# FFN gate/up projections recast with weights stationary, so the activations come out feature-major without PE transposes

A Trainium2 kernel in Tile, reviewed for correctness before it was run.

## The reference

~~~python
import jax, jax.numpy as jnp
from jax import lax
import numpy as np
D_MODEL = 1024
BATCH = 1
SEQ = 256
DEPTH = 1
MIX_WIDTH = D_MODEL
HEAD_DIM = 64
ATTN_WIDTH = MIX_WIDTH // 2
GMLP_WIDTH = MIX_WIDTH - ATTN_WIDTH
N_ATTN_HEADS = ATTN_WIDTH // HEAD_DIM
N_GMLP_HEADS = GMLP_WIDTH // HEAD_DIM
GMLP_HEAD_DIM = GMLP_WIDTH // N_GMLP_HEADS
IN_PROJ_WIDTH = 3 * ATTN_WIDTH + 2 * GMLP_WIDTH
MOBA_BLOCK = 256
MOBA_TOPK = 3
Q_CHUNK = 32
GMLP_CHUNK = 128
D_FF = 2816
ROPE_THETA = 10000.0
NORM_EPS = 1e-6
N_MOD = 9
NEG_INF = -1e30
kernel_name = "hymba_moba_gmlp_macaron_adaln"
def rmsnorm(x, g):
    xf = x.astype(jnp.float32)
    y = xf * lax.rsqrt(jnp.mean(xf * xf, axis=-1, keepdims=True) + NORM_EPS)
    return (y * g.astype(jnp.float32)).astype(x.dtype)
def layernorm(x, g, b):
    xf = x.astype(jnp.float32)
    mu = jnp.mean(xf, axis=-1, keepdims=True)
    var = jnp.mean(jnp.square(xf - mu), axis=-1, keepdims=True)
    y = (xf - mu) * lax.rsqrt(var + NORM_EPS)
    return (y * g.astype(jnp.float32) + b.astype(jnp.float32)).astype(x.dtype)
def modulate(x, shift, scale):
    return x * (1 + scale[:, None, :]) + shift[:, None, :]
def swiglu(x, w_gu, w_down):
    g, u = jnp.split(x @ w_gu, 2, axis=-1)
    return (jax.nn.silu(g) * u) @ w_down
def rope(x, pos):
    half = x.shape[-1] // 2
    inv_freq = ROPE_THETA ** (-jnp.arange(half, dtype=jnp.float32) / half)
    ang = pos[:, None] * inv_freq[None, :]
    cos = jnp.cos(ang)[None, :, None, :]
    sin = jnp.sin(ang)[None, :, None, :]
    xf = x.astype(jnp.float32)
    x1, x2 = xf[..., :half], xf[..., half:]
    return jnp.concatenate([x1 * cos - x2 * sin, x2 * cos + x1 * sin], axis=-1).astype(x.dtype)
def moba_attention(q, k, v):
    B, S, H, dh = q.shape
    n_blk = -(-S // MOBA_BLOCK)
    s_pad = n_blk * MOBA_BLOCK
    k_sel = min(MOBA_TOPK, n_blk)
    pad = ((0, 0), (0, s_pad - S), (0, 0), (0, 0))
    q, k, v = (jnp.pad(t, pad).transpose(0, 2, 1, 3) for t in (q, k, v))
    kb = k.reshape(B, H, n_blk, MOBA_BLOCK, dh)
    vb = v.reshape(B, H, n_blk, MOBA_BLOCK, dh)
    k_mean = jnp.mean(kb.astype(jnp.float32), axis=3)
    n_chunks = s_pad // Q_CHUNK
    q_chunks = q.reshape(B, H, n_chunks, Q_CHUNK, dh).transpose(2, 0, 1, 3, 4)
    scale = dh ** -0.5
    b_idx = jnp.arange(B)[:, None, None, None]
    h_idx = jnp.arange(H)[None, :, None, None]
    blk_ids = jnp.arange(n_blk)
    def one_chunk(args):
        qc, ci = args
        q_pos = ci * Q_CHUNK + jnp.arange(Q_CHUNK)
        own = q_pos[0] // MOBA_BLOCK
        gate = jnp.einsum('bhqd,bhnd->bhqn', qc.astype(jnp.float32), k_mean)
        gate = jnp.where(blk_ids < own, gate, NEG_INF)
        _, top_idx = lax.top_k(gate, k_sel)
        sel_valid = jnp.arange(k_sel) < own
        own_idx = jnp.broadcast_to(own, top_idx.shape[:-1] + (1,)).astype(top_idx.dtype)
        idx = jnp.concatenate([top_idx, own_idx], axis=-1)
        kg = kb[b_idx, h_idx, idx]
        vg = vb[b_idx, h_idx, idx]
        s = jnp.einsum('bhqd,bhqnkd->bhqnk', qc, kg).astype(jnp.float32) * scale
        key_pos = own * MOBA_BLOCK + jnp.arange(MOBA_BLOCK)
        own_mask = key_pos[None, :] <= q_pos[:, None]
        sel_mask = jnp.broadcast_to(sel_valid[None, :, None], (Q_CHUNK, k_sel, MOBA_BLOCK))
        mask = jnp.concatenate([sel_mask, own_mask[:, None, :]], axis=1)
        s = jnp.where(mask, s, NEG_INF)
        p = jax.nn.softmax(s.reshape(B, H, Q_CHUNK, -1), axis=-1).reshape(s.shape)
        return jnp.einsum('bhqnk,bhqnkd->bhqd', p.astype(vg.dtype), vg)
    out = lax.map(one_chunk, (q_chunks, jnp.arange(n_chunks)))
    out = out.transpose(1, 0, 3, 2, 4).reshape(B, s_pad, H, dh)[:, :S]
    return out.reshape(B, S, H * dh)
def gmlp_spatial_gating(u, v, ln_g, ln_b, w_s, b_s):
    B, S, _ = u.shape
    v = layernorm(v, ln_g, ln_b)
    n_c = S // GMLP_CHUNK
    causal = jnp.tril(jnp.ones((GMLP_CHUNK, GMLP_CHUNK), dtype=bool))
    w = jnp.where(causal[None], w_s, 0)
    vc = v.reshape(B, n_c, GMLP_CHUNK, N_GMLP_HEADS, GMLP_HEAD_DIM)
    mixed = jnp.einsum('hts,bnshd->bnthd', w, vc) + b_s.T[None, None, :, :, None]
    return u * mixed.reshape(B, S, GMLP_WIDTH)
def setup_inputs(seed: int = 0) -> dict:
    key = jax.random.key(seed)
    ks = jax.random.split(key, 20)
    f32 = jnp.float32
    nrm = lambda k, shape, s: jax.random.normal(k, shape, f32) * s
    L, D = DEPTH, D_MODEL
    return {
        "x": nrm(ks[0], (BATCH, SEQ, D), 1.0),
        "c": nrm(ks[1], (BATCH, D), 1.0),
        "w_ada": nrm(ks[2], (L, D, N_MOD * D), 0.5 * D ** -0.5),
        "b_ada": nrm(ks[3], (L, N_MOD * D), 0.01),
        "norm_ffn1": 1.0 + nrm(ks[4], (L, D), 0.01),
        "w_ffn1_gu": nrm(ks[5], (L, D, 2 * D_FF), D ** -0.5),
        "w_ffn1_down": nrm(ks[6], (L, D_FF, D), D_FF ** -0.5),
        "norm_mix": 1.0 + nrm(ks[7], (L, D), 0.01),
        "w_in": nrm(ks[8], (L, D, IN_PROJ_WIDTH), D ** -0.5),
        "gmlp_ln_g": 1.0 + nrm(ks[9], (L, GMLP_WIDTH), 0.01),
        "gmlp_ln_b": nrm(ks[10], (L, GMLP_WIDTH), 0.01),
        "gmlp_w_s": nrm(ks[11], (L, N_GMLP_HEADS, GMLP_CHUNK, GMLP_CHUNK), GMLP_CHUNK ** -0.5),
        "gmlp_b_s": 1.0 + nrm(ks[12], (L, N_GMLP_HEADS, GMLP_CHUNK), 0.01),
        "g_attn_out": 1.0 + nrm(ks[13], (L, ATTN_WIDTH), 0.01),
        "g_gmlp_out": 1.0 + nrm(ks[14], (L, GMLP_WIDTH), 0.01),
        "w_out": nrm(ks[15], (L, MIX_WIDTH, D), MIX_WIDTH ** -0.5),
        "norm_ffn2": 1.0 + nrm(ks[16], (L, D), 0.01),
        "w_ffn2_gu": nrm(ks[17], (L, D, 2 * D_FF), D ** -0.5),
        "w_ffn2_down": nrm(ks[18], (L, D_FF, D), D_FF ** -0.5),
        "norm_final": 1.0 + nrm(ks[19], (D,), 0.01),
    }
def reference(x, c, w_ada, b_ada, norm_ffn1, w_ffn1_gu, w_ffn1_down, norm_mix, w_in,
              gmlp_ln_g, gmlp_ln_b, gmlp_w_s, gmlp_b_s, g_attn_out, g_gmlp_out, w_out,
              norm_ffn2, w_ffn2_gu, w_ffn2_down, norm_final):
    B, S, D = x.shape
    pos = jnp.arange(S, dtype=jnp.float32)
    c_act = jax.nn.silu(c)
    h = x
    for l in range(DEPTH):
        mod = c_act @ w_ada[l] + b_ada[l]
        (sh1, sc1, gt1, sh2, sc2, gt2, sh3, sc3, gt3) = jnp.split(mod, N_MOD, axis=-1)
        y = modulate(rmsnorm(h, norm_ffn1[l]), sh1, sc1)
        h = h + 0.5 * gt1[:, None, :] * swiglu(y, w_ffn1_gu[l], w_ffn1_down[l])
        y = modulate(rmsnorm(h, norm_mix[l]), sh2, sc2)
        proj = y @ w_in[l]
        q, k, v, gu, gv = jnp.split(
            proj, np.cumsum([ATTN_WIDTH, ATTN_WIDTH, ATTN_WIDTH, GMLP_WIDTH]).tolist(), axis=-1)
        q = rope(q.reshape(B, S, N_ATTN_HEADS, HEAD_DIM), pos)
        k = rope(k.reshape(B, S, N_ATTN_HEADS, HEAD_DIM), pos)
        v = v.reshape(B, S, N_ATTN_HEADS, HEAD_DIM)
        attn_out = moba_attention(q, k, v)
        gmlp_out = gmlp_spatial_gating(jax.nn.gelu(gu), jax.nn.gelu(gv), gmlp_ln_g[l],
                                       gmlp_ln_b[l], gmlp_w_s[l], gmlp_b_s[l])
        merged = jnp.concatenate([rmsnorm(attn_out, g_attn_out[l]),
                                  rmsnorm(gmlp_out, g_gmlp_out[l])], axis=-1)
        h = h + gt2[:, None, :] * (merged @ w_out[l])
        y = modulate(rmsnorm(h, norm_ffn2[l]), sh3, sc3)
        h = h + 0.5 * gt3[:, None, :] * swiglu(y, w_ffn2_gu[l], w_ffn2_down[l])
    return rmsnorm(h, norm_final)
_first_inputs = setup_inputs
def setup_inputs(seed=0):
    import zlib
    import numpy as np
    out = dict(_first_inputs(seed))
    spreads = {}
    factors = {'b_ada': 4.248,
     'norm_ffn1': 8.0,
     'norm_mix': 8.0,
     'gmlp_ln_g': 8.0,
     'gmlp_ln_b': 8.0,
     'gmlp_b_s': 8.0,
     'g_attn_out': 8.0,
     'g_gmlp_out': 8.0,
     'norm_ffn2': 8.0,
     'norm_final': 5.68}
    for name, (base, spread) in spreads.items():
        noise = np.random.default_rng([zlib.crc32(name.encode()), seed]).standard_normal(out[name].shape)
        drawn = base * np.exp(spread * noise) if base else spread * noise
        out[name] = __import__('jax').numpy.asarray(drawn.astype(out[name].dtype))
    for name, factor in factors.items():
        out[name] = (out[name] * factor).astype(out[name].dtype)
    return out
_narrow_inputs = setup_inputs
def setup_inputs(seed=0):
    out = dict(_narrow_inputs(seed))
    wider = {'gmlp_ln_g': 12.0,
     'gmlp_ln_b': 12.0,
     'gmlp_b_s': 12.0,
     'g_attn_out': 12.0,
     'g_gmlp_out': 12.0,
     'norm_ffn2': 6.98,
     'norm_final': 6.66}
    for name, times in wider.items():
        mean = out[name].mean()
        out[name] = (mean + times * (out[name] - mean)).astype(out[name].dtype)
    return out
_drawn_inputs = setup_inputs
def setup_inputs(seed=0):
    import zlib
    import numpy as np
    out = dict(_drawn_inputs(seed))
    spreads = {}
    factors = {'gmlp_ln_g': 3.041, 'gmlp_ln_b': 2.921}
    for name, (base, spread) in spreads.items():
        noise = np.random.default_rng([zlib.crc32(name.encode()), seed]).standard_normal(out[name].shape)
        drawn = base * np.exp(spread * noise) if base else spread * noise
        out[name] = __import__('jax').numpy.asarray(drawn.astype(out[name].dtype))
    for name, factor in factors.items():
        out[name] = (out[name] * factor).astype(out[name].dtype)
    return out
~~~

## The kernel before

This version passed the check below.

Parts that the change does not touch are left out, as marked.

~~~python
from contextlib import ExitStack
import concourse.bass as bass
import concourse.tile as tile
from concourse import mybir
from concourse.masks import make_identity
from concourse._compat import with_exitstack
F32 = mybir.dt.float32
F32R = mybir.dt.float32r
AF = mybir.ActivationFunctionType
ALU = mybir.AluOpType
AX = mybir.AxisListType
P = 128
D = 1024
S = 256
NT = S // P
KT = D // P
FF = 2816
NB = FF // 256
NH = 8
DH = 64
EPS = 1e-6
NEG = -1e30
NFIRST = 4
FW = NFIRST * 256
UNITS = 22
WBUFS = 10
RBUFS = 8
HOLD = 3
AHEAD = 4
LEAD = 1
GAP = 3
DOWNS = {4: (0, 1), 5: (2, 3), 6: (4,), 7: (5,), 8: (6,), 9: (7,)}
FORDER = (2, 3, 0, 1)
OPEN = """
e.1.0 e.0.0 d.0.0 d.0.1 s.0.v e.1.1 e.0.1 d.1.0 s.1.v e.1.2 x.0.0.1.a b x.0.1.3.a a.1.0 x.1.0.1.a a.0.0 e.0.2 p p p p
p p p p p p p p p p p p p p p p p p t.0 x.1.1.3.a c.1.0 c.0.0 t.1 g.0.0.0.1.a d.1.1 t.2 G.0.0.0.1 y.0 t.3 p p p p p
q.1.v l.0 m.0.0.0.0 g.0.0.1.1.a m.0.0.0.1 q.0.a G.0.0.1.1 q.3.a q.2.v g.0.1.0.1.a m.0.0.1.0 d.2.0 g.0.1.1.1.a
G.0.1.0.1 m.0.0.1.1 G.0.1.1.1 m.0.1.0.0 a.1.1 e.1.3 m.0.1.0.1 g.1.0.0.1.a m.0.1.1.0 g.1.0.1.1.a a.0.1 e.0.3 m.0.1.1.1
c.1.1 c.0.1 d.2.1 G.1.0.0.1 y.1 z k l.1 G.1.0.1.1 m.1.0.0.0 g.1.1.0.1.a a.1.2 m.1.0.0.1 d.3.0 g.1.1.1.1.a m.1.0.1.0
G.1.1.0.1 g.2.0.0.2.a e.1.4 m.1.0.1.1 G.1.1.1.1 a.0.2 m.1.1.0.0 e.0.4 m.1.1.0.1 c.1.2 c.0.2 m.1.1.1.0 d.3.1 G.2.0.0.2
y.2 m.1.1.1.1 l.2 d.4.0 a.1.3 g.2.1.0.2.a m.2.0.0.0 m.2.0.0.1 G.2.1.0.2 e.1.5 g.3.0.0.2.a m.2.0.1.0 m.2.0.1.1 a.0.3
e.0.5 m.2.1.0.0 c.1.3 m.2.1.0.1 c.0.3 d.4.1 G.3.0.0.2 y.3 m.2.1.1.0 m.2.1.1.1 l.3 d.5.0 a.1.4 g.3.1.0.2.a m.3.0.0.0
m.3.0.0.1 G.3.1.0.2 e.1.6 m.3.0.1.0 g.4.0.0.2.a m.3.0.1.1 a.0.4 e.0.6 m.3.1.0.0 c.1.4 m.3.1.0.1 c.0.4 d.5.1 G.4.0.0.2
y.4 m.3.1.1.0 m.3.1.1.1 l.4 d.6.0 a.1.5 m.4.0.0.0 g.4.1.0.2.a m.4.0.0.1 G.4.1.0.2 e.1.7 m.4.0.1.0 g.5.0.0.2.a
m.4.0.1.1 a.0.5 e.0.7 m.4.1.0.0 c.1.5 m.4.1.0.1 c.0.5 d.6.1 G.5.0.0.2 y.5 m.4.1.1.0 m.4.1.1.1 l.5 d.7.0 a.1.6
m.5.0.0.0 g.5.1.0.2.a m.5.0.0.1 G.5.1.0.2 d.7.1 m.5.0.1.0 g.6.0.0.2.a m.5.0.1.1 a.0.6 m.5.1.0.0 c.1.6 m.5.1.0.1 c.0.6
G.6.0.0.2 y.6 m.5.1.1.0 m.5.1.1.1 l.6 a.1.7 m.6.0.0.0 g.6.1.0.2.a m.6.0.0.1 G.6.1.0.2 m.6.0.1.0 g.7.0.0.2.a m.6.0.1.1
a.0.7 m.6.1.0.0 g.7.1.0.2.a c.1.7 m.6.1.0.1 c.0.7 G.7.0.0.2 y.7 m.6.1.1.0 m.6.1.1.1 l.7 u G.7.1.0.2 m.7.0.0.0
m.7.0.0.1 w.0 w.1 m.7.0.1.0 m.7.0.1.1 A.0.0.0 A.0.0.1 A.0.1.0 A.0.1.1 w.2 m.7.1.0.0 m.7.1.0.1 A.1.0.0 A.1.0.1
m.7.1.1.0 m.7.1.1.1 A.1.1.0 A.1.1.1 w.3
"""
MIX = """
w D.0.8.0 T.10 f D.0.8.1 D.0.9.1 w D.0.9.0 D.0.10.0 w f f D.0.10.1 R.m.0.0 R.m.0.1 S.m.0 Z.m.0.0 D.1.8.0 D.1.8.1
D.1.9.1 f Z.m.0.1 Y.m.0.0 D.1.10.0 Y.m.0.1 D.1.10.1 D.1.9.0 P.0.k.0 P.0.q.3 R.m.1.1 P.0.q.2 R.m.1.0 P.0.q.0
S.m.1 f Z.m.1.0 w Z.m.1.1 P.0.q.1 w ro.0.0 Y.m.1.0 P.0.k.1 Y.m.1.1 P.0.k.3 w P.0.k.2 P.1.q.0 P.1.k.3 P.1.q.3
ro.1.0 P.1.q.2 w w tq.1.0 f w w P.1.k.0 tq.0.0 P.1.k.2 P.1.q.1 w w sc.0.1 sc.0.0 w ro.0.1 mx.0.1 f P.0.v.2 w
mx.0.0 P.1.k.1 w P.0.v.0 ex.0.0 P.0.v.3 P.0.v.1 P.1.v.3 tq.0.1 ro.1.1 f P.1.v.2 w w P.1.v.0 tq.1.1 vt.0 f
P.1.v.1 w sc.1.1 P.1.gv.2 sc.1.0 sc.1.3 mx.1.1 w w mx.1.3 sc.1.2 w mx.1.0 f mx.1.2 P.0.gv.3 P.0.gv.1 ex.0.1 vt.1
ex.1.0 pt.0.3 f pt.0.1 f ex.1.1 f w f P.1.gv.1 f ex.1.3 w ex.1.2 w P.0.gv.0 P.0.gv.2 gv.0 P.0.gu.1 P.1.gv.3
pv.0.3 gs.0 pt.0.2 P.1.gv.0 pv.0.1 gv.1 pt.0.0 gn.0 w gs.1 pv.0.2 pt.1.0 P.1.gu.0 P.0.gu.0 P.1.gu.2 pv.0.0 as.0
pt.1.1 pt.1.2 gn.1 P.1.gu.1 aq.0 P.0.gu.2 w f P.0.gu.3 pv.1.1 pt.1.3 gu.0 an.0 pv.1.0 f mt.0.0 P.1.gu.3 f pv.1.2
pv.1.3 f gu.1 f ga.0 ml.0.0 as.1 w aq.1 ga.1 gb.0 wo.0.1.0 gq.0 an.1 wo.0.1.1 gb.1 gq.1 wo.0.0.1 mt.0.1 gw.0 w f
mt.1.0 ml.1.0 gw.1 f w wo.0.0.0 w wo.0.3.0 f mt.1.1 wo.0.2.0 w wo.0.2.1 wo.0.3.1 ml.0.1 ml.1.1 f R.f.0.0 R.f.0.1
f S.f.0 f f Z.f.0.0 f wo.1.1.0 wo.1.3.0 wo.1.0.0 wo.1.2.0 Z.f.0.1 wo.1.3.1 Y.f.0.0 wo.1.2.1 Y.f.0.1 wo.1.0.1
wo.1.1.1 g.0.0.0 g.0.0.2 g.0.0.1 R.f.1.0 R.f.1.1 f S.f.1 Z.f.1.0 g.0.0.3 w w Z.f.1.1 f g.0.1.0 x.0.0 Y.f.1.0
Y.f.1.1 g.0.1.2 g.0.1.3 g.0.1.1 g.1.0.0 w x.0.1 w g.1.0.1 w g.1.0.2 w g.1.1.3 w g.1.0.3 g.1.1.0 x.1.0 w g.1.1.1
g.1.1.2 w x.1.1 w w w w
"""
class Paced:
    def __init__(self, engine, cost):
        self.engine, self.cost, self.t = engine, cost, 0.0
    def __getattr__(self, name):
        def issue(out, *args, **kw):
            self.t += self.cost(name, out, args)
            return getattr(self.engine, name)(out, *args, **kw)
        return issue
def _columns(ap):
# ... lines 78 to 88 left out
def tile_decoder_layer(ctx: ExitStack, tc, i, out):
    nc = tc.nc
    vec, ten = Paced(nc.vector, _vector_cost), Paced(nc.tensor, _tensor_cost)
    wp = ctx.enter_context(tc.tile_pool(name="wp", bufs=WBUFS))
    const = ctx.enter_context(tc.tile_pool(name="const", bufs=1))
    sm = ctx.enter_context(tc.tile_pool(name="sm", bufs=4))
    opening = ExitStack()
    op = opening.enter_context(tc.tile_pool(name="opening", bufs=4))
    ps_acc = ctx.enter_context(tc.tile_pool(name="ps_acc", bufs=4, space=bass.MemoryType.PSUM))
    ps_mm = ctx.enter_context(tc.tile_pool(name="ps_mm", bufs=2, space=bass.MemoryType.PSUM))
    ps_tr = ctx.enter_context(tc.tile_pool(name="ps_tr", bufs=2, space=bass.MemoryType.PSUM))
    def row_bcast(ap, n):
        return bass.AP(tensor=ap.tensor, offset=ap.offset, ap=[[0, P], [1, n]])
    def unit(name, shape, dtype=F32):
        return units[0].tile(shape, dtype, tag="u", name=name)
    units = []
    def open_units():
        opening.close()
        units.append(ctx.enter_context(tc.tile_pool(name="u2", bufs=UNITS)))
    def psa(name):
        return ps_acc.tile([P, 512], F32, tag="acc", name=name)
    def psm(name):
        return ps_mm.tile([P, 512], F32, tag="mm", name=name)
    def pst(name):
        return ps_tr.tile([P, 512], F32, tag="tr", name=name)
    def tsl(t):
        return slice(t * P, (t + 1) * P)
    def nsl(n):
        return slice(n * 512, (n + 1) * 512)
    c_one = const.tile([1, D], F32, name="c_one")
    cols = const.tile([P, 88], F32, name="cols")
    h = [const.tile([P, D], F32, name=f"h{t}") for t in range(NT)]
    nc.scalar.dma_start(cols, i["cols"])
    nc.sync.dma_start(c_one, i["c"])
    for t in range(NT):
        nc.sync.dma_start(h[t], i["x"][0, tsl(t), :])
    c_col, b_sh, b_sc, n_w = cols[:, 0:8], {}, {}, {}
    for x, comp in enumerate((0, 3, 6)):
# ... lines 127 to 130 left out
    ones = const.tile([1, P], F32, name="ones")
    vec.memset(ones, 1.0)
    mhalf = const.tile([P, 1], F32, name="mhalf")
    vec.memset(mhalf, -0.5)
    warm = const.tile([1, P], F32, name="warm")
    nc.scalar.activation(warm, ones, AF.Silu)
    c_row = const.tile([P, D], F32, name="c_row")
    for n in range(2):
        p = pst(f"pc{n}")
        ten.matmul(p, ones, c_one[:, nsl(n)], start=True, stop=True)
        nc.scalar.activation(c_row[:, nsl(n)], p, AF.Silu)
    ident = const.tile([P, P], F32, name="ident")
    make_identity(nc, ident)
    onesr = const.tile([P, P], F32R, name="onesr")
    vec.tensor_scalar(onesr, ident, 0.0, 1.0, op0=ALU.mult, op1=ALU.add)
    identr = const.tile([P, P], F32R, name="identr")
    vec.tensor_copy(identr, ident)
    maskr = const.tile([P, 2, P], F32R, name="maskr")
    def make_mask():
        mask = op.tile([P, P], F32, name="mask", bufs=1)
        nc.gpsimd.memset(mask, 0.0)
        nc.gpsimd.affine_select(out=mask, in_=mask, pattern=[[-1, P]], base=0,
                                channel_multiplier=1, compare_op=ALU.is_ge, fill=NEG)
        vec.tensor_scalar(maskr[:, 0, :], mask, 0.0, None, op0=ALU.mult)
        vec.tensor_copy(maskr[:, 1, :], mask)
    weights, fill = [], []
    ready, unused, live = {}, set(), set()
    keep, fill_at, auto = [0], [0.0], [False]
    def add_weight(key, srcs, shape, n=1024):
        def run():
            nm = "_".join(str(x) for x in key)
            raw = wp.tile([P, 1024], F32, tag="raw", name=f"raw_{nm}", bufs=RBUFS)
            wh = wp.tile([P, 1024], F32R, tag="wh", name=f"wh_{nm}")
            wl = wp.tile([P, 1024], F32R, tag="wl", name=f"wl_{nm}")
            for view, src in srcs(raw[:, :n]):
                nc.sync.dma_start(view, src)
            nc.scalar.activation(wh[:, :n], raw[:, :n], AF.Copy)
            vec.tensor_tensor(wl[:, :n], raw[:, :n], wh[:, :n].bitcast(F32), op=ALU.subtract)
            ready[key] = (shape(wh[:, :n]), shape(wl[:, :n]))
            unused.add(key)
            live.add(key)
        weights.append((key, run))
    def gu_item(tag, w, b, kq):
        def srcs(raw):
            yield raw, w[b, kq]
        add_weight((tag, b, kq), srcs, lambda t: t.rearrange("p (k n) -> p k n", k=2))
    def cols_item(tag, w, c, kq):
        def srcs(raw):
            yield raw, w[c, kq]
        add_weight((tag, kq), srcs, lambda t: t.rearrange("p (k n) -> p k n", k=2))
    def rows_item(tag, w, b, k):
        def srcs(raw):
# ... lines 183 to 186 left out
    GATES = (2, 5, 8)
    def ada_item(comp, k):
        def run():
            raw = wp.tile([P, 1024], F32, tag="raw", bufs=RBUFS, name=f"ada{comp}_{k}")
            if comp in GATES:
                if k == 0:
                    adaacc[comp] = const.tile([P, D], F32, tag="acc", name=f"acc{comp}", bufs=1)
                    nc.gpsimd.memset(adaacc[comp], 0.0)
                    nc.gpsimd.dma_start(adaacc[comp][0:1, :], i["b_ada"][0:1, comp * D:(comp + 1) * D])
                acc = adaacc[comp]
                nc.sync.dma_start(raw, i["w_gate"][GATES.index(comp), tsl(k), :])
                vec.scalar_tensor_tensor(acc, raw, c_col[:, k:k + 1], acc, op0=ALU.mult, op1=ALU.add)
            else:
                nc.sync.dma_start(raw, i["w_shsc"][COMPS.index(comp), tsl(k), :])
                ada_sum(comp, k, raw)
        fill.append((("ada", comp, k), run))
    def ada_sum(comp, k, raw):
        if comp not in adaacc:
            adaacc[comp] = sm.tile([P, KT], F32, tag="adasum", name=f"sum{comp}")
        vec.scalar_tensor_tensor(raw, raw, 1.0, c_row, op0=ALU.mult, op1=ALU.mult,
                                 accum_out=adaacc[comp][:, k:k + 1])
    COMPS = (0, 1, 3, 4, 6, 7)
    def ada_split(comp):
        def run():
            adahl[comp] = []
            for n in range(2):
                ah = unit(f"acch{comp}_{n}", [P, 512], F32R)
                al = unit(f"accl{comp}_{n}", [P, 512], F32R)
                nc.scalar.activation(ah, adaacc[comp][:, nsl(n)], AF.Copy)
                vec.tensor_tensor(al, adaacc[comp][:, nsl(n)], ah.bitcast(F32), op=ALU.subtract)
                adahl[comp].append((ah, al))
        fill.append((("adas", comp), run))
    def ada_row(comp, mul):
        def run():
            r = const.tile([P, D], F32, tag="adarow", name=f"ada_row{comp}", bufs=2)
            for n in range(2):
                ah, al = adahl[comp][n]
                p = pst(f"pada{comp}_{n}")
                ten.matmul(p, onesr, ah, start=True, stop=False)
                ten.matmul(p, onesr, al, start=False, stop=True)
                nc.scalar.activation(r[:, nsl(n)], p, AF.Copy, scale=mul)
            adarow[comp] = r
        fill.append((("adar", comp), run))
    adacol = {}
    def ada_col(comp, ks=slice(0, KT)):
        if comp not in adacol:
            adacol[comp] = sm.tile([P, KT], F32, tag="adacol", name=f"ada_col{comp}")
# ... lines 234 to 236 left out
        elif ks.stop - ks.start == 1:
            vec.scalar_tensor_tensor(r, adaacc[comp][:, ks], b_sc[comp][:, ks], n_w[comp][:, ks],
                                     op0=ALU.add, op1=ALU.mult)
        else:
            vec.tensor_tensor(r, adaacc[comp][:, ks], b_sc[comp][:, ks], op=ALU.add)
            vec.tensor_tensor(r, r, n_w[comp][:, ks], op=ALU.mult)
    nrow = {}
    def norm_row(name, ap):
        def run():
            nrow[name] = [unit(f"{name}{n}", [P, 512]) for n in range(2)]
            for n in range(2):
                nc.sync.dma_start(nrow[name][n], row_bcast(ap[nsl(n)], 512))
# ... lines 249 to 252 left out
    def done(key):
        live.discard(key)
    def need(key):
        if key not in ready:
            upto(weights, key)
        unused.discard(key)
        return ready[key]
    def tick():
        vec.t = max(vec.t, ten.t)
        while auto[0] and vec.t < ten.t + LEAD:
            if not fillers(1):
                return
    def fillers(n):
        for _ in range(n):
            w = weights and len(live) < WBUFS
            f = len(fill) > keep[0] and ten.t >= fill_at[0]
            if w and (len(unused) < AHEAD or not f):
                weights.pop(0)[1]()
            elif f:
                if fill[0][0][0] == "ada":
                    fill_at[0] = max(fill_at[0], ten.t) + GAP
                fill.pop(0)[1]()
            else:
                return False
        return True
    def rstd_of(parts, name):
        v = sm.tile([P, 1], F32, tag="var", name=f"v_{name}")
        r = sm.tile([P, 1], F32, tag="rstd", name=f"r_{name}")
# ... lines 281 to 284 left out
        nc.gpsimd.tensor_tensor(r, v, mhalf, op=ALU.pow)
        return r
    def mean_sq(x, n, name, junk=None):
        ss = sm.tile([P, 1], F32, tag="ss", name=f"ss_{name}", bufs=6)
        if junk is None:
            junk = unit(f"j_{name}", [P, 512])
        nc.scalar.activation(junk, x, AF.Square, scale=float(n) ** -0.5, accum_out=ss)
        return ss
    yh = const.tile([P, KT, S], F32R, name="yh")
    yl = const.tile([P, KT, S], F32R, name="yl")
    def transposed(src, name):
        p = pst(f"tr_{name}")
        for k in range(4):
            ten.transpose(p[:, tsl(k)], src[:, tsl(k)], ident)
        return p
    def split_into(p, dh, dl):
        pv = p.rearrange("p (k n) -> p k n", k=4)
        nc.scalar.activation(dh, pv, AF.Copy)
        vec.tensor_tensor(dl, pv, dh.bitcast(F32), op=ALU.subtract)
    def mm3(ps, lh, ll, wh, wl, first, last, low_last=False):
        rest = [(ll, wh), (lh, wl)]
        if low_last:
            rest.reverse()
        ten.matmul(ps, lh, wh, start=first, stop=False)
        ten.matmul(ps, *rest[0], start=False, stop=False)
        ten.matmul(ps, *rest[1], start=False, stop=last)
        tick()
    def k_part(ps, t, kq, key, first=None, last=None):
        wh, wl = need(key + (kq,))
        for k in range(2):
            kk = kq * 2 + k
            mm3(ps, yh[:, kk, tsl(t)], yl[:, kk, tsl(t)], wh[:, k, :], wl[:, k, :],
                kk == 0 if first is None else first and k == 0, kk == KT - 1 if last is None else last and k == 1)
    def out_rows(po, t, lh, ll, w, first, last):
        wh, wl = w
        ops = []
        for n in range(2):
            for a, x, st, sp in ((lh, wh, first, False), (lh, wl, False, False), (ll, wh, False, last)):
                ops.append(lambda n=n, a=a, x=x, st=st, sp=sp: ten.matmul(
                    po[t][n], a, x[:, nsl(n)], start=st, stop=sp))
        return ops
    def run(ops, n=None):
        for _ in range(len(ops) if n is None else min(n, len(ops))):
            ops.pop(0)()
            tick()
    class Ffn:
        def __init__(self, name):
            self.name = name
            self.a, self.pa = {}, {}
            self.po = None
        def act_t(self, b, t, ps):
            sg = unit(f"sg_{self.name}{b}{t}", [P, 256])
            a = unit(f"a_{self.name}{b}{t}", [P, 256])
            nc.scalar.activation(sg, ps[:, 0:256], AF.Silu)
            vec.tensor_tensor(a, sg, ps[:, 256:512], op=ALU.mult)
            self.pa.setdefault(b, {})[t] = a
        def turn(self, b):
            p = pst(f"pa_{self.name}{b}")
            pv = p.rearrange("p (k n) -> p k n", k=2)
            for t in range(NT):
                for k in range(2):
                    ten.transpose(pv[:, k, tsl(t)], self.pa[b][t][:, tsl(k)], ident)
            ah = unit(f"ah_{self.name}{b}", [P, 2, S], F32R)
            al = unit(f"al_{self.name}{b}", [P, 2, S], F32R)
            nc.scalar.activation(ah, pv, AF.Copy)
            vec.tensor_tensor(al, pv, ah.bitcast(F32), op=ALU.subtract)
            self.a[b] = (ah, al)
        def gate_up(self, b, turns=()):
            ps = [psm(f"pg{self.name}{b}{t}") for t in range(NT)]
            turns = list(turns)
            for kq in range(4):
                for t in range(NT):
                    k_part(ps[t], t, kq, ("gu" + self.name, b))
                    if turns and kq:
                        self.turn(turns.pop(0))
                    if kq == 3:
                        self.act_t(b, t, ps[t])
                done(("gu" + self.name, b, kq))
            assert not turns
        def down_ops(self, b, k, t, last=None):
            if self.po is None:
                self.po = [[psa(f"po{self.name}{t}{n}") for n in range(2)] for t in range(NT)]
            ah, al = self.a[b]
            return out_rows(self.po, t, ah[:, k, tsl(t)], al[:, k, tsl(t)], need(("d" + self.name, b, k)),
                            b == 0 and k == 0, (b == NB - 1 and k == 1) if last is None else last)
        def down(self, b, ts=range(NT), free=True):
            for k in range(2):
                for t in ts:
                    run(self.down_ops(b, k, t))
                if free:
                    done(("d" + self.name, b, k))
    class Chain:
        def __init__(self, t, name):
            self.t, self.name = t, name
            self.parts, self.z = [], {}
        def residual(self, n, po, gt):
            t = self.t
            s = nsl(n)
            tmp = unit(f"res_{self.name}{t}{n}", [P, 512])
            vec.tensor_tensor(tmp, po[t][n], gt[:, s], op=ALU.mult)
            vec.tensor_tensor(h[t][:, s], h[t][:, s], tmp, op=ALU.add)
            self.parts.append(mean_sq(h[t][:, s], D, f"{self.name}{t}{n}"))
        def rstd(self):
            self.r = rstd_of(self.parts, f"{self.name}{self.t}")
        def scaled(self, n):
            z = self.z[n] = unit(f"z_{self.name}{self.t}{n}", [P, 512])
            if n == 0:
                vec.tensor_scalar(z, h[self.t][:, nsl(n)], self.r, None, op0=ALU.mult)
            else:
                nc.scalar.activation(z, h[self.t][:, nsl(n)], AF.Copy, scale=self.r)
        def turn(self, n, scol, shcol):
            p = transposed(self.z[n], f"{self.name}{self.t}{n}")
            y = unit(f"y_{self.name}{self.t}{n}", [P, 4, P])
            for k in range(4):
                kk = n * 4 + k
                sc, sh = scol[:, kk:kk + 1], shcol[:, kk:kk + 1]
                nc.scalar.activation(y[:, k, :], p[:, tsl(k)], AF.Identity, scale=sc, bias=sh)
            ks = slice(n * 4, n * 4 + 4)
            dh, dl = yh[:, ks, tsl(self.t)], yl[:, ks, tsl(self.t)]
            nc.scalar.activation(dh, y, AF.Copy)
            vec.tensor_tensor(dl, y, dh.bitcast(F32), op=ALU.subtract)
    gu1, d1, w_in, w_out = i["gu1"], i["w_ffn1_down"][0], i["w_in"], i["w_out"][0]
    gu2, d2 = i["gu2"], i["w_ffn2_down"][0]
    def gu_plan(tag, b):
        return [(tag, b, kq) for kq in range(4)]
    def row_plan(tag, bs):
        return [(tag, b, k) for b in bs for k in range(2)]
    plan = []
    for b in range(NFIRST, NB):
        plan += gu_plan("gu1", b)
        plan += row_plan("d1", DOWNS.get(b, ()))
    plan += row_plan("d1", range(NB - HOLD, NB))
    def put_comp(comp, mul=None):
        for k in range(KT):
            ada_item(comp, k)
            if k == 5 and late:
                ada_row(*late.pop())
        if mul:
# ... lines 423 to 426 left out
    def put(e):
# ... lines 428 to 437 left out
        elif e[0] == "in":
            cols_item("in" + e[1], w_in, e[2], e[3])
    for name, c in (("q", 0), ("k", 1), ("v", 2), ("gv", 4), ("gu", 3)):
        plan += [("in", name, c, kq) for kq in range(4)]
    plan += row_plan("wo", range(4))
    for b in range(NB):
# ... lines 444 to 460 left out
    keep[0] += len(fill)
    f1 = Ffn("1")
    first, raws, xn, rx, xnT, ys, splits, px = {}, {}, {}, {}, {}, {}, {}, {}
    seen = set()
    def once(key, *before):
        assert key not in seen and all(x in seen for x in before), key
        seen.add(key)
    def count(*head):
        return sum(1 for k in seen if k[:len(head)] == head)
    def open_s(t, e):
        xn[t] = op.tile([P, D], F32, tag="x", name=f"xn{t}", bufs=2)
        ss = sm.tile([P, 1], F32, tag="ss", name=f"ss_x{t}", bufs=6)
        if e == "v":
            vec.scalar_tensor_tensor(xn[t], h[t], 1.0 / D, h[t], op0=ALU.mult, op1=ALU.mult, accum_out=ss)
        else:
            nc.scalar.activation(xn[t], h[t], AF.Square, scale=float(D) ** -0.5, accum_out=ss)
        rx[t] = rstd_of([ss], f"x{t}")
    def open_x(t, j, n, e):
        s = slice(j * 256, (j + n) * 256)
        if e == "v":
            vec.tensor_scalar(xn[t][:, s], h[t][:, s], rx[t], None, op0=ALU.mult)
        else:
            nc.scalar.activation(xn[t][:, s], h[t][:, s], AF.Copy, scale=rx[t])
        for q in range(j, j + n):
            xn[t, q] = True
    def open_b():
        sc = cols[:, 8:80].rearrange("p (x y k) -> p x y k", x=3, y=3)[:, :, 1, :]
        vec.tensor_scalar(sc, sc, 1.0, None, op0=ALU.add)
    def open_z():
        nc.scalar.activation(c_col, c_col, AF.Silu)
    def open_t(j):
        assert (0, j) in xn and (1, j) in xn
        px[j] = psa(f"px{j}").rearrange("p (k n) -> p k n", k=2)
        for j2 in range(2):
            for t in range(NT):
                ten.transpose(px[j][:, j2, tsl(t)], xn[t][:, tsl(2 * j + j2)], ident)
    def open_q(j, e):
        xnT[j] = op.tile([P, 2, S], F32, tag="xT", name=f"xnT{j}")
        ks = slice(1 if j == 0 else 0, 2)
        if e == "v":
            vec.tensor_copy(xnT[j][:, ks, :], px[j][:, ks, :])
        else:
            nc.scalar.activation(xnT[j][:, ks, :], px[j][:, ks, :], AF.Copy)
    def raw_of(key):
        assert len(raws) < RBUFS
        raws[key] = wp.tile([P, 1024], F32, tag="raw", bufs=RBUFS, name="raw_" + "_".join(str(x) for x in key))
        return raws[key]
    def open_e(comp, j):
        nc.sync.dma_start(raw_of(("ada", comp, j)), i["w_shsc"][COMPS.index(comp), tsl(j), :])
    def open_a(comp, j):
        once(("a", comp, j))
        ada_sum(comp, j, raws.pop(("ada", comp, j)))
    def open_c(comp, j):
        once(("c", comp, j), ("a", comp, j))
        ada_col(comp, slice(j, j + 1))
    def open_y(j):
        js = slice(j, j + 1)
        once(("y", j), ("c", 0, j), ("c", 1, j))
        y = ys[j] = op.tile([P, S], F32, tag="y0", name=f"y0_{j}", bufs=3)
        for d in (yh[:, j, :], y):
            nc.scalar.activation(d, (xnT[j // 2] if j else px[0])[:, j % 2, :], AF.Identity,
                                 scale=adacol[1][:, js], bias=adacol[0][:, js])
    def open_l(j):
        once(("l", j))
        vec.tensor_tensor(yl[:, j, :], ys.pop(j), yh[:, j, :].bitcast(F32), op=ALU.subtract)
    def open_d(j, x):
        raw = raw_of(("first", j, x))
        f, n = FORDER[2 * x], j % 2 * 512
        nc.sync.dma_start(raw.rearrange("p (b n) -> p b n", b=2),
                          gu1[f:f + 2, j // 2, :, n:n + 512].rearrange("b p n -> p b n"))
        live.add(("first", j, x))
    def open_g(j, x, c, n, e):
        for q in range(c, c + n):
            once(("g", j, x, q))
        if (j, x) not in splits:
            splits[j, x] = [wp.tile([P, 2, 512], F32R, tag=f"w{q}", name=f"w{q}_first_{j}_{x}") for q in "hl"]
        wh, raw = splits[j, x][0][:, c:c + n], raws["first", j, x].rearrange("p (b n) -> p b n", b=2)[:, c:c + n]
        if e == "v":
            vec.tensor_copy(wh, raw)
        else:
            nc.scalar.activation(wh, raw, AF.Copy)
    def open_G(j, x, c, n):
        for q in range(c, c + n):
            once(("G", j, x, q), ("g", j, x, q))
        wh, wl = splits[j, x]
        raw = raws["first", j, x].rearrange("p (b n) -> p b n", b=2)
        vec.tensor_tensor(wl[:, c:c + n], raw[:, c:c + n], wh[:, c:c + n].bitcast(F32), op=ALU.subtract)
        if count("G", j, x) == 2:
            del raws["first", j, x]
    def open_m(j, x, c, t):
        wh, wl = splits[j, x]
        b = FORDER[2 * x + c]
        if (b, t) not in first:
            first[b, t] = (psm, pst, psa, psa)[2 * x + c](f"f{b}{t}")
        once(("m", b, t, j), ("l", j), ("G", j, x, c))
        n = count("m", b, t)
        mm3(first[b, t], yh[:, j, tsl(t)], yl[:, j, tsl(t)], wh[:, c, :], wl[:, c, :], n == 1, n == KT, j == 0)
        if all(("m", FORDER[2 * x + q], u, j) in seen for q in range(2) for u in range(NT)):
            done(("first", j, x))
    def open_A(x, c, t):
        b = FORDER[2 * x + c]
        once(("A", b, t))
        assert count("m", b, t) == KT
        f1.act_t(b, t, first[b, t])
    def open_u():
        open_units()
    def open_w(n):
        assert all(("ada", q, KT - 1) not in raws for q in range(2))
        upto(weights, ("gu1", NFIRST, n))
    def open_k():
        make_mask()
    def open_p():
        if "idle" not in first:
            first["idle"] = pst("idle")
        ten.transpose(first["idle"][:, 0:P], ident, ident)
    steps = {k[5:]: v for k, v in locals().items() if k.startswith("open_") and len(k) == 6}
    for e in OPEN.split():
        e = e.split(".")
        steps[e[0]](*[int(x) if x.isdigit() else x for x in e[1:]])
    auto[0] = True
    waiting = list(FORDER)
    for b in range(NFIRST, NB):
        f1.gate_up(b, [waiting.pop(0) for _ in range(min(4, len(waiting)))])
        waiting.append(b)
        for x in DOWNS.get(b, ()):
            if x not in f1.a:
                f1.turn(x)
                waiting.remove(x)
            f1.down(x)
    seen.clear()
    f2 = Ffn("2")
    po_w = {}
    chains = {("m", t): Chain(t, "m") for t in range(NT)}
    chains.update({("f", t): Chain(t, "f") for t in range(NT)})
    chain_in = {"m": lambda: (f1.po, adarow.get(2), adacol.get(4), adacol.get(3)),
                "f": lambda: (po_w, adarow.get(5), adacol.get(7), adacol.get(6))}
    def step_T(b):
        f1.turn(b)
    def step_D(t, b, k):
        once(("D", t, b, k))
        run(f1.down_ops(b, k, t, last=count("D", t) == 2 * HOLD))
        if count("D", 0, b, k) + count("D", 1, b, k) == 2:
            done(("d1", b, k))
    def step_R(c, t, n):
        assert count("D", t) == 2 * HOLD if c == "m" else count("wo", t) == 8
        once(("R", c, t, n))
        upto(fill, ("adar", {"m": 2, "f": 5}[c]))
# ... lines 608 to 615 left out
    def step_Y(c, t, n):
        once(("Y", c, t, n), ("Z", c, t, n))
        assert c == "m" or count("P", t) == 20
        upto(fill, ("adac", {"m": 4, "f": 7}[c]))
        scol, shcol = chain_in[c]()[2:]
        chains[c, t].turn(n, scol, shcol)
    def half_row(name):
        t = unit(f"row_{name}", [P, 512])
        nc.sync.dma_start(t, row_bcast(i[name][0], 512))
        return t
    ln_g, ln_b = half_row("gmlp_ln_g"), half_row("gmlp_ln_b")
    rope = const.tile([P, NT, 2, 32], F32, name="rope")
    nc.sync.dma_start(rope, i["rope"].rearrange("(t p) c d -> p t c d", p=P))
    wsT = []
    for q in range(2):
        wsT.append(unit(f"wsT{q}", [P, 4, P]))
        nc.sync.dma_start(wsT[q], i["w_s"][q])
        nc.gpsimd.affine_select(out=wsT[q], in_=wsT[q], pattern=[[0, 4], [1, P]], base=0,
                                channel_multiplier=-1, compare_op=ALU.is_ge, fill=0.0)
    vn, ug, v_mv, v_r, v_half = {}, {}, {}, {}, {}
    proj = {}
    def step_P(t, name, kq):
        if (t, name) not in proj:
            proj[t, name] = {"q": (psm, psa), "k": (psm, psa), "v": (psm, psm), "gv": (psm, psm),
                             "gu": (psa, psa)}[name][t](f"pp_{name}{t}")
        n = count("P", t, name)
        once(("P", t, name, kq), ("Y", "m", t, kq // 2))
        k_part(proj[t, name], t, kq, ("in" + name,), n == 0, n == 3)
        if count("P", 0, name, kq) + count("P", 1, name, kq) == 2:
            done(("in" + name, kq))
    def whole(t, name):
        assert count("P", t, name) == 4
        return proj[t, name]
    def step_gv(t):
        once(("gv", t))
        x = vn[t] = unit(f"vn{t}", [P, 512])
        nc.scalar.activation(x, whole(t, "gv"), AF.Gelu_apprx_tanh)
    def step_gs(t):
        once(("gs", t), ("gv", t))
        st = sm.tile([P, 6], F32, tag="bst", name=f"bst{t}")
        mv = v_mv[t] = sm.tile([P, 2], F32, tag="bmv", name=f"bmv{t}")
# ... lines 657 to 659 left out
    def step_gn(t):
        once(("gn", t), ("gs", t))
        x = vn[t]
        vec.scalar_tensor_tensor(x, x, v_mv[t][:, 0:1], ln_g, op0=ALU.subtract, op1=ALU.mult)
        for q in range(2):
            if q not in v_half:
                v_half[q] = unit(f"vh{q}", [P, NT, 256])
            f = slice(q * 256, q * 256 + 256)
            vec.scalar_tensor_tensor(v_half[q][:, t, :], x[:, f], v_r[t], ln_b[:, f], op0=ALU.mult, op1=ALU.add)
    def step_gu(t):
        once(("gu", t))
        ug[t] = unit(f"ug{t}", [P, 512])
        nc.scalar.activation(ug[t], whole(t, "gu"), AF.Gelu_apprx_tanh)
    qkT = {}
    roped = {}
    def step_ro(n, t):
        once(("ro", n, t))
        x = whole(t, "qk"[n]).rearrange("p (h two d) -> p h two d", h=NH, two=2)
        xr = []
        o = unit(f"ro{n}{t}", [P, NH, 2, 32])
        for c in range(2):
            tab = rope[:, t, c, None, None, :].to_broadcast([P, NH, 2, 32])
            xr.append(unit(f"xr{n}{t}{c}", [P, NH, 2, 32]))
            vec.tensor_tensor(xr[c], x, tab, op=ALU.mult)
        vec.tensor_tensor(o[:, :, 0, :], xr[0][:, :, 0, :], xr[1][:, :, 1, :], op=ALU.subtract)
        vec.tensor_tensor(o[:, :, 1, :], xr[0][:, :, 1, :], xr[1][:, :, 0, :], op=ALU.add)
        roped[n, t] = o
    def step_tq(n, t):
        once(("tq", n, t), ("ro", n, t))
        p = transposed(roped[n, t].rearrange("p h two d -> p (h two d)"), f"qk{n}{t}")
        qkT[n, t] = unit(f"qkT{n}{t}", [P, 4, P])
        nc.scalar.activation(qkT[n, t], p.rearrange("p (k n) -> p k n", k=4), AF.Copy)
    g_out = half_row("g_gmlp_out")
    a_out = half_row("g_attn_out")
    merged = {}
    def step_mt(half, t):
        once(("mt", half, t), ("an", t) if half == 0 else ("gw", t))
        p = transposed((attn, gated)[half][t], f"mg{half}{t}")
        dh = unit(f"mh{half}{t}", [P, 4, P], F32R)
        nc.scalar.activation(dh, p.rearrange("p (k n) -> p k n", k=4), AF.Copy)
        merged[half, t] = (dh, p)
    def step_ml(half, t):
        once(("ml", half, t), ("mt", half, t))
        dh, p = merged[half, t]
# ... lines 704 to 746 left out
    def step_mx(t, q):
        once(("mx", t, q), ("sc", t, q))
        hb, par, h0 = sc_of(t, q)
        if t not in sums:
            sums[t] = (sm.tile([P, NH], F32, tag="mx", name=f"mx{t}"), sm.tile([P, NH], F32, tag="su", name=f"su{t}"))
# ... lines 752 to 786 left out
    def step_as(t):
        once(("as", t))
        assert count("pv", t) == NH // 2
        rz = sm.tile([P, NH], F32, tag="rz", name=f"rz{t}")
# ... lines 791 to 811 left out
    ps2 = {}
    def step_g(t, b, kq):
        if (t, b) not in ps2:
            ps2[t, b] = psm(f"pg2{b}{t}")
# ... lines 816 to 844 left out
    for b in range(2, NB):
        f2.gate_up(b, waiting)
        waiting = [b]
        if b <= NB - HOLD + 1:
            f2.down(b - 2)
    last = waiting.pop()
    for b in waiting:
        f2.turn(b)
    for t in range(NT):
        c = Chain(t, "z")
        z = [unit(f"zo{t}{n}", [P, 512]) for n in range(2)]
        def add(n, po, o, square=True):
            s = slice(n * 512 + o.start, n * 512 + o.stop)
            tmp = unit(f"res_z{t}{s.start}", [P, o.stop - o.start])
# ... lines 859 to 872 left out
        if apart:
# ... lines 874 to 882 left out
            v = sm.tile([P, 1], F32, tag="var", name=f"v2_z{t}")
# ... lines 884 to 918 left out
def kernel(**inputs):
# ... lines 920 to 925 left out
    for name, a in _lay_out(inputs).items():
        arrays[f"in_{name}_dram"] = a
        args[name] = nc.dram_tensor(f"in_{name}_dram", a.shape, _mybir.dt.from_np(a.dtype), kind="ExternalInput").ap()
    out = nc.dram_tensor("out_0_dram", (1, S, D), F32, kind="ExternalOutput").ap()
# ... lines 930 to 935 left out
~~~

## The change

Except in FFN2 blocks 0 and 1, the gate and up products of both FFNs are computed with the weight columns as the stationary operand and the 256 tokens as the moving operand. Each such 256-feature block then lands in PSUM as one gate bank and one up bank, each holding two 128-feature halves. Silu and the multiply run once per block over `[P, 2, S]`. The result already has the layout that the down projection reads, so `turn` only has to split it into high and low parts, and the banks alternate between the `mm` and `tr` pools.

~~~diff
--- before.py
+++ after.py
@@ -45,10 +45,9 @@
 m.4.0.1.1 a.0.5 e.0.7 m.4.1.0.0 c.1.5 m.4.1.0.1 c.0.5 d.6.1 G.5.0.0.2 y.5 m.4.1.1.0 m.4.1.1.1 l.5 d.7.0 a.1.6
 m.5.0.0.0 g.5.1.0.2.a m.5.0.0.1 G.5.1.0.2 d.7.1 m.5.0.1.0 g.6.0.0.2.a m.5.0.1.1 a.0.6 m.5.1.0.0 c.1.6 m.5.1.0.1 c.0.6
 G.6.0.0.2 y.6 m.5.1.1.0 m.5.1.1.1 l.6 a.1.7 m.6.0.0.0 g.6.1.0.2.a m.6.0.0.1 G.6.1.0.2 m.6.0.1.0 g.7.0.0.2.a m.6.0.1.1
 a.0.7 m.6.1.0.0 g.7.1.0.2.a c.1.7 m.6.1.0.1 c.0.7 G.7.0.0.2 y.7 m.6.1.1.0 m.6.1.1.1 l.7 u G.7.1.0.2 m.7.0.0.0
-m.7.0.0.1 w.0 w.1 m.7.0.1.0 m.7.0.1.1 A.0.0.0 A.0.0.1 A.0.1.0 A.0.1.1 w.2 m.7.1.0.0 m.7.1.0.1 A.1.0.0 A.1.0.1
-m.7.1.1.0 m.7.1.1.1 A.1.1.0 A.1.1.1 w.3
+m.7.0.0.1 w.0 w.1 m.7.0.1.0 m.7.0.1.1 A.0.0 A.0.1 w.2 m.7.1.0.0 m.7.1.0.1 A.1.0 m.7.1.1.0 m.7.1.1.1 A.1.1 w.3
 """
 MIX = """
 w D.0.8.0 T.10 f D.0.8.1 D.0.9.1 w D.0.9.0 D.0.10.0 w f f D.0.10.1 R.m.0.0 R.m.0.1 S.m.0 Z.m.0.0 D.1.8.0 D.1.8.1
 D.1.9.1 f Z.m.0.1 Y.m.0.0 D.1.10.0 Y.m.0.1 D.1.10.1 D.1.9.0 P.0.k.0 P.0.q.3 R.m.1.1 P.0.q.2 R.m.1.0 P.0.q.0
@@ -308,8 +307,17 @@
         ten.matmul(ps, lh, wh, start=first, stop=False)
         ten.matmul(ps, *rest[0], start=False, stop=False)
         ten.matmul(ps, *rest[1], start=False, stop=last)
         tick()
+    def mm3w(bank, c, wh, wl, mh, ml, first, last, low_last=False):
+        o = bank[:, c, :]
+        rest = [(wh, ml), (wl, mh)]
+        if low_last:
+            rest.reverse()
+        ten.matmul(o, wh, mh, start=first and c == 0, stop=False, skip_group_check=True)
+        ten.matmul(o, *rest[0], start=False, stop=False, skip_group_check=True)
+        ten.matmul(o, *rest[1], start=False, stop=last and c == 1, skip_group_check=True)
+        tick()
     def k_part(ps, t, kq, key, first=None, last=None):
         wh, wl = need(key + (kq,))
         for k in range(2):
             kk = kq * 2 + k
@@ -337,30 +345,42 @@
             a = unit(f"a_{self.name}{b}{t}", [P, 256])
             nc.scalar.activation(sg, ps[:, 0:256], AF.Silu)
             vec.tensor_tensor(a, sg, ps[:, 256:512], op=ALU.mult)
             self.pa.setdefault(b, {})[t] = a
+        def act(self, b, g, u):
+            sg = unit(f"sg_{self.name}{b}", [P, 2, S])
+            a = unit(f"a_{self.name}{b}", [P, 2, S])
+            nc.scalar.activation(sg, g, AF.Silu)
+            vec.tensor_tensor(a, sg, u, op=ALU.mult)
+            self.pa[b] = a
         def turn(self, b):
-            p = pst(f"pa_{self.name}{b}")
-            pv = p.rearrange("p (k n) -> p k n", k=2)
-            for t in range(NT):
-                for k in range(2):
-                    ten.transpose(pv[:, k, tsl(t)], self.pa[b][t][:, tsl(k)], ident)
+            pv = self.pa[b]
+            if isinstance(pv, dict):
+                pv = pst(f"pa_{self.name}{b}").rearrange("p (k n) -> p k n", k=2)
+                for t in range(NT):
+                    for k in range(2):
+                        ten.transpose(pv[:, k, tsl(t)], self.pa[b][t][:, tsl(k)], ident)
             ah = unit(f"ah_{self.name}{b}", [P, 2, S], F32R)
             al = unit(f"al_{self.name}{b}", [P, 2, S], F32R)
             nc.scalar.activation(ah, pv, AF.Copy)
             vec.tensor_tensor(al, pv, ah.bitcast(F32), op=ALU.subtract)
             self.a[b] = (ah, al)
         def gate_up(self, b, turns=()):
-            ps = [psm(f"pg{self.name}{b}{t}") for t in range(NT)]
+            get = (psm, pst)[b % 2]
+            banks = [get(f"p{q}{self.name}{b}").rearrange("p (c n) -> p c n", c=2) for q in "gu"]
             turns = list(turns)
             for kq in range(4):
-                for t in range(NT):
-                    k_part(ps[t], t, kq, ("gu" + self.name, b))
+                wh, wl = need(("gu" + self.name, b, kq))
+                for k in range(2):
+                    kk = kq * 2 + k
+                    for q in range(2):
+                        for c in range(2):
+                            cs = slice(q * 256 + c * P, q * 256 + c * P + P)
+                            mm3w(banks[q], c, wh[:, k, cs], wl[:, k, cs], yh[:, kk, :], yl[:, kk, :], kk == 0, kk == KT - 1)
                     if turns and kq:
                         self.turn(turns.pop(0))
-                    if kq == 3:
-                        self.act_t(b, t, ps[t])
                 done(("gu" + self.name, b, kq))
+            self.act(b, *banks)
             assert not turns
         def down_ops(self, b, k, t, last=None):
             if self.po is None:
                 self.po = [[psa(f"po{self.name}{t}{n}") for n in range(2)] for t in range(NT)]
@@ -550,19 +570,21 @@
     def open_m(j, x, c, t):
         wh, wl = splits[j, x]
         b = FORDER[2 * x + c]
         if (b, t) not in first:
-            first[b, t] = (psm, pst, psa, psa)[2 * x + c](f"f{b}{t}")
+            first[b, t] = (psm, pst, psa, psa)[2 * x + c](f"f{b}{t}").rearrange("p (c n) -> p c n", c=2)
         once(("m", b, t, j), ("l", j), ("G", j, x, c))
         n = count("m", b, t)
-        mm3(first[b, t], yh[:, j, tsl(t)], yl[:, j, tsl(t)], wh[:, c, :], wl[:, c, :], n == 1, n == KT, j == 0)
-        if all(("m", FORDER[2 * x + q], u, j) in seen for q in range(2) for u in range(NT)):
+        for half in range(2):
+            cs = slice(t * 256 + half * P, t * 256 + half * P + P)
+            mm3w(first[b, t], half, wh[:, c, cs], wl[:, c, cs], yh[:, j, :], yl[:, j, :], n == 1, n == KT, j == 0)
+        if all(("m", FORDER[2 * x + q], u, j) in seen for q in range(2) for u in range(2)):
             done(("first", j, x))
-    def open_A(x, c, t):
+    def open_A(x, c):
         b = FORDER[2 * x + c]
-        once(("A", b, t))
-        assert count("m", b, t) == KT
-        f1.act_t(b, t, first[b, t])
+        once(("A", b))
+        assert count("m", b, 0) == KT and count("m", b, 1) == KT
+        f1.act(b, first[b, 0], first[b, 1])
     def open_u():
         open_units()
     def open_w(n):
         assert all(("ada", q, KT - 1) not in raws for q in range(2))
~~~

## The check

The check is the build for the chip, then a run in the instruction-level simulator with its race detector on. The run must end, and the outputs must be finite and agree with the reference within bounds. The ways it can end:

A. it passes
B. a data race: two accesses to the same memory (SBUF, PSUM or DRAM) that nothing orders, a PSUM bank conflict among them
C. a semaphore race: a wait that different increments can meet, or an increment or clear that is not ordered with a wait and can change what the wait sees
D. deadlock or hang: instructions wait on each other for ever, whether the build finds the cycle, the simulator stops, or the run times out
E. NaN or inf turns up in an output or on the way
F. wrong values: finite, but they differ from the reference by more than the check allows
G. a read of memory that was never written or still holds another tile's data, or an access out of bounds
H. the build refuses the kernel: no space, an operand or instruction that the hardware rules do not allow, or a check of the builder such as low-precision accumulation
I. the chip stops the program with an error

## The review, before the run

**Accumulation bits (least trusted).** `mm3w` interleaves two accumulations in one 2 KiB bank: half `c=0` in columns 0–255 and half `c=1` in columns 256–511.
- Only `start=first and c == 0` sets the start flag. The Trainium skill's PSUM page says this clears the written bits of the whole bank on every quadrant the output touches. M is 128, so all four quadrants are cleared.
- The first `c=1` matmul therefore finds its bits clear and overwrites. No later start touches the bank. This is that page's first idiom, with disjoint columns.
- It needs `c=0` to run before `c=1`. Both call sites emit them in that order, and Tile gives two TensorE instructions on one bank of a tensor queue order only, which is enough here because both use the same row tile.
- The one stop flag is on the last `c=1` matmul, and all three calls pass `skip_group_check=True`. What remains open is whether the builder or simulator keeps group state for the `c=0` half.

**`open_m`.** `t` now selects gate or up.
- `cs = t*256 + half*P` fits a 512-column block of 256 gate then 256 up, as in `act_t`.
- `n == 1` and `n == KT` count eight `j` steps per `(b, t)`, and each step does both halves.
- `y.j` and `l.j` fill all 256 tokens, and `once` demands `l` and `G` first. `low_last` keeps its meaning.
- The four `A.x.c` steps follow both `m.7.x.c.*`, and the asserts require 8 and 8.

**`gate_up` indexing.** `wh[:, k, cs]` is `[128, 128]`, `yh[:, kk, :]` is `[128, 256]`, and the output is `[128, 256]`, or 1 KiB at offset 0 or 1 KiB of a bank. All operands are F32R tiles already used in matmuls.

**Layout into `turn`.** The old transposes gave `pv[:, k, token]` with features on partitions. The new `a` is `[P, 2, S]` with the same meaning. FFN2 blocks 0 and 1 still come through the MIX steps, and the `isinstance(pv, dict)` branch handles `act_t` output.

**PSUM slots.**
- `f2x` holds both `mm` slots, `f3x` both `tr` slots, and `f0x` and `f1x` the four `acc` slots. The `A` steps release them before block 4 takes `mm`, block 5 takes `tr`, and `po` takes `acc`.
- FFN2 block 2 uses `mm` while `turn(0)` and `turn(1)` use `tr`. Later turns use no PSUM.

**`ada_row` during an odd block.** `tick()` can emit `pst(f"pada…")` while both `tr` slots hold the gate and up banks.
- The `pada` matmul must then wait for `act`. The remaining `gate_up` matmuls do not depend on it and may be scheduled ahead, so there is no cycle.
- If it falls between the first writes of the two banks, the order is g, pada0, pada1, u. Each `pada` is freed by its own ScalarE copy, so this also drains.

**SBUF units.** A block now needs one `sg` and one `a` instead of two each. At block 4 the peak is about 4 `a`, 8 `ah`/`al`, a few `ada` splits and 2 more, under 22. The turns, at most 4, fit the 6 places where `kq` is nonzero.

**Weights.** `need` runs once per `kq`, and `done` follows all 24 matmuls of that `kq`. Live counts stay bounded by `WBUFS`.

**Engine races.** ScalarE reads the gate bank and VectorE the up bank, both after the final matmuls through Tile dependencies. The multiply has only one PSUM input.

**Names.** FFN2 block 10 creates `pg210`, `sg_210` and `a_210`. MIX already makes `pg210` for block 1, token tile 0, and `act_t` would make the other two. Tags are explicit, so slots are unaffected. Loop tiles that share a variable name suggest that repeated names are legal, but no line shown proves it.

**Numerics.** The same three high/low products are accumulated in fp32. One exact-layout transpose disappears.

**Unseen code.** The closing section uses `last` in lines not shown. It is safe if it goes through `f2.turn` and `f2.a`, and would break if it indexed `f2.pa[last][t]`.

Chances: A 0.81, B 0.02, C 0.01, D 0.03, E 0.01, F 0.04, G 0.03, H 0.05, I 0.00.

Forecast: A

## The result

The version deadlocked.

~~~text
DeadlockException: Deadlock detected!
Tile pada2_0_1574 (needed by I-1575, InstMatmult from kernel.py::74) is waiting for a slot of tag 'tr' of pool 'ps_tr' (bufs=2); all of that tag's slots are held by pg17_1501, pu17_1502.
Tile ada4_2_1729 (needed by I-1730, InstDMACopy from kernel.py::199) is waiting for a slot of tag 'raw' of pool 'wp' (bufs=8); all of that tag's slots are held by ada3_7_1627, ada4_0_1664, ada4_1_1689, raw_d1_6_1_1585, raw_gu1_9_0_1615, raw_gu1_9_1_1650, raw_gu1_9_2_1674, raw_gu1_9_3_1699.
If the tiles on a line above must be live at the same time, raise bufs= for their tag or give some of them another tag.
  line 952, in kernel: with _tile.TileContext(nc) as tc:
~~~

## The repair

A later version passed the same check. Against the failing version:

~~~diff
--- before.py
+++ after.py
@@ -177,18 +177,19 @@
         def srcs(raw):
             yield raw, w[c, kq]
         add_weight((tag, kq), srcs, lambda t: t.rearrange("p (k n) -> p k n", k=2))
     def rows_item(tag, w, b, k):
         def srcs(raw):
             r0 = b * 256 + k * P
             yield raw, w[r0:r0 + P, :]
         add_weight((tag, b, k), srcs, lambda t: t)
     adaacc, adahl, adarow = {}, {}, {}
+    spare = [pst]
     GATES = (2, 5, 8)
     def ada_item(comp, k):
         def run():
             raw = wp.tile([P, 1024], F32, tag="raw", bufs=RBUFS, name=f"ada{comp}_{k}")
             if comp in GATES:
                 if k == 0:
                     adaacc[comp] = const.tile([P, D], F32, tag="acc", name=f"acc{comp}", bufs=1)
                     nc.gpsimd.memset(adaacc[comp], 0.0)
                     nc.gpsimd.dma_start(adaacc[comp][0:1, :], i["b_ada"][0:1, comp * D:(comp + 1) * D])
@@ -214,19 +215,19 @@
                 nc.scalar.activation(ah, adaacc[comp][:, nsl(n)], AF.Copy)
                 vec.tensor_tensor(al, adaacc[comp][:, nsl(n)], ah.bitcast(F32), op=ALU.subtract)
                 adahl[comp].append((ah, al))
         fill.append((("adas", comp), run))
     def ada_row(comp, mul):
         def run():
             r = const.tile([P, D], F32, tag="adarow", name=f"ada_row{comp}", bufs=2)
             for n in range(2):
                 ah, al = adahl[comp][n]
-                p = pst(f"pada{comp}_{n}")
+                p = spare[0](f"pada{comp}_{n}")
                 ten.matmul(p, onesr, ah, start=True, stop=False)
                 ten.matmul(p, onesr, al, start=False, stop=True)
                 nc.scalar.activation(r[:, nsl(n)], p, AF.Copy, scale=mul)
             adarow[comp] = r
         fill.append((("adar", comp), run))
     adacol = {}
     def ada_col(comp, ks=slice(0, KT)):
         if comp not in adacol:
             adacol[comp] = sm.tile([P, KT], F32, tag="adacol", name=f"ada_col{comp}")
@@ -359,33 +360,34 @@
                 for t in range(NT):
                     for k in range(2):
                         ten.transpose(pv[:, k, tsl(t)], self.pa[b][t][:, tsl(k)], ident)
             ah = unit(f"ah_{self.name}{b}", [P, 2, S], F32R)
             al = unit(f"al_{self.name}{b}", [P, 2, S], F32R)
             nc.scalar.activation(ah, pv, AF.Copy)
             vec.tensor_tensor(al, pv, ah.bitcast(F32), op=ALU.subtract)
             self.a[b] = (ah, al)
         def gate_up(self, b, turns=()):
-            get = (psm, pst)[b % 2]
+            get, spare[0] = (psm, pst) if b % 2 == 0 else (pst, psm)
             banks = [get(f"p{q}{self.name}{b}").rearrange("p (c n) -> p c n", c=2) for q in "gu"]
             turns = list(turns)
             for kq in range(4):
                 wh, wl = need(("gu" + self.name, b, kq))
                 for k in range(2):
                     kk = kq * 2 + k
                     for q in range(2):
                         for c in range(2):
                             cs = slice(q * 256 + c * P, q * 256 + c * P + P)
                             mm3w(banks[q], c, wh[:, k, cs], wl[:, k, cs], yh[:, kk, :], yl[:, kk, :], kk == 0, kk == KT - 1)
                     if turns and kq:
                         self.turn(turns.pop(0))
                 done(("gu" + self.name, b, kq))
             self.act(b, *banks)
+            spare[0] = pst
             assert not turns
         def down_ops(self, b, k, t, last=None):
             if self.po is None:
                 self.po = [[psa(f"po{self.name}{t}{n}") for n in range(2)] for t in range(NT)]
             ah, al = self.a[b]
             return out_rows(self.po, t, ah[:, k, tsl(t)], al[:, k, tsl(t)], need(("d" + self.name, b, k)),
                             b == 0 and k == 0, (b == NB - 1 and k == 1) if last is None else last)
         def down(self, b, ts=range(NT), free=True):
             for k in range(2):
~~~

## Which parts matter

Each of these was run through the same check:

- only the part of the repair at lines 186 to 186 (from `GATES = (2, 5, 8)`) of the failing version: deadlocked, as before
- the repair without its part at lines 223 to 223 (from `p = pst(f"pada{comp}_{n}")`) of the failing version: deadlocked, as before
- the repair without its part at lines 368 to 368 (from `get = (psm, pst)[b % 2]`) of the failing version: deadlocked, as before
- the repair without its part at lines 383 to 383 (from `assert not turns`) of the failing version: passed the check

## Why

The fault is the bank choice in `gate_up`, `get = (psm, pst)[b % 2]`, combined with `p = pst(f"pada{comp}_{n}")` in `ada_row`. The PSUM pool `ps_tr` has `bufs=2`. An odd block takes both slots, one for gate and one for up, and keeps them until `self.act(b, *banks)` after the whole `kq` loop.

Inside that loop every `mm3w` ends in `tick()`. Through `fillers`, `tick()` can emit an `ada_row` item, which asks for a `tr` slot of its own. The earlier `gate_up` took its banks from `psm`, so it held no `tr` slot across its `kq` loop.

**Code order.** The holders are `pg17` and `pu17`. By the name pattern `p{q}{self.name}{b}` they are the gate and up banks of FFN 1, block 7, which is odd. They carry numbers 1501 and 1502. The waiter `pada2_0` has 1574, so it comes after them.

The numbers look like one shared counter, since tile 1574 is needed by I-1575 and tile 1729 by I-1730. On that reading at most 71 numbers lie between `pu17` and `pada2_0`. Block 7 needs 4·2·4·3 = 96 matmuls, so at least 25 of them, and `act`, come after the `pada2_0` matmul.

**The cycle.**
- The `pada2_0` matmul on TensorE waits for a `tr` slot.
- Both slots wait for `act(7)` to read the banks.
- `act(7)` waits for the rest of block 7's matmuls, also on TensorE and later in code order.

Since both banks were still held, the likeliest reading is that those matmuls did not get past the blocked one. Weights were not what held them. In the plan `gu1_7` comes before `d1_6_1`, and no `gu1_7` tile appears among the eight held `raw` slots, so they had already been split.

**The second line** of the message is most likely a consequence. All eight held `raw` tiles have numbers above 1574, so they piled up after the stall until the ninth, `ada4_2`, found no slot. The repair changes nothing about `raw`, and both lines are gone.

**The repair.** `spare[0]` names the pool that the current block is not using: `pst` in even blocks and `psm` in odd ones. `ada_row` draws from it. In an odd block the `mm` slots were last held by the preceding even block or by an earlier `pada` tile, and the reads that free them come earlier in code order. The request therefore waits only on earlier work. This cures the fault rather than silencing the check.

The runs of parts agree:
- `spare = [pst]` alone deadlocks.
- Leaving `pst` in `ada_row` deadlocks.
- Leaving the old `get` line, so that `spare[0]` stays `pst`, deadlocks.
- Without the reset `spare[0] = pst` after `act` the version passes, so the reset plays no part in this failure.

The weight-stationary layout, the shared start flag in `mm3w`, `skip_group_check=True`, `open_m` and the new `turn` all stay as they were in the passing version. None of them had to change for the deadlock to go.

**Not settled.** The message does not show which of block 7's remaining instructions were left behind the blocked matmul. It does not print the waits that kept each `raw` tile from its reader. The exact `kq` trip at which `pada2_0` was emitted is also not shown.

## On a chip

The build stops here, so no program reaches a chip. If the instructions were issued in this order, TensorE would wait on a bank that cannot be freed until its own later matmuls have run. The Trainium skill's page "TensorE: Matmul & The Clock Gate" says matmuls keep program order and only weight loads are pulled ahead, so the kernel would hang; this was not run.

## The review in hindsight

The review found the exact place. It wrote that `tick()` can emit `pst(f"pada…")` "while both `tr` slots hold the gate and up banks", then closed the suspicion with "The remaining `gate_up` matmuls do not depend on it and may be scheduled ahead, so there is no cycle." That step counted on the scheduler to reorder, but the kernel is traced under `tc.manual_schedule()`, where each engine keeps its written order. D was left at 0.03.

The code showed the risk without a run. The `pada` matmuls and the rest of the block are both issued through `ten`, so they share one engine. `self.act(b, *banks)`, the only release, stands after the loop that contains every `tick()` of `gate_up`. `ps_tr` has `bufs=2`, and both slots are held. A `pada` tile requested inside that loop therefore precedes, in code order, the work that frees its slot. The version before took both `gate_up` banks from `psm`.

The checks on written bits, column slices, layout and `turn` were right: that code is unchanged in the passing version.

## What to carry to other kernels

When a change makes a long-lived tile take every slot of a pool, list every other user of that tag, including work that filler or pacing calls insert inside the loop. If such a user comes before the release in code order and on the same engine as the work that leads to the release, and that engine's order is fixed, as by `tc.manual_schedule()`, treat it as a deadlock. Do not count on the scheduler to move ready work ahead of it. Drawing the filler's tile from a pool that the loop is not holding removed the cycle here.
